# A change to a kernel

A Trainium2 kernel in Tile. Each change is traced through the code before it is run; then its result is given, and at the end why.

## The inputs

From the reference program:

~~~python
D_MODEL = 1024
BATCH = 1
SEQ = 256
DEPTH = 2
GRID_W = 64
CTX_LEN = 256
CHUNK = 128
CONV_W = 5
RMS_EPS = 1e-6
LN_EPS = 1e-5
ROPE_BASE = 10000.0
SSD_HEADS = 16
SSD_HEAD_DIM = 64
SSD_INNER = SSD_HEADS * SSD_HEAD_DIM
SSD_GROUPS = 4
SSD_STATE = 128
SSD_CONV_DIM = SSD_INNER + 2 * SSD_GROUPS * SSD_STATE
RET_HEADS = 4
RET_QK_DIM = 128
RET_V_DIM = 256
RET_QK = RET_HEADS * RET_QK_DIM
RET_V = RET_HEADS * RET_V_DIM
AB_IN_SIZES = (SSD_INNER, SSD_CONV_DIM, SSD_HEADS, RET_QK, RET_QK, RET_V, RET_V)
AB_IN = sum(AB_IN_SIZES)
AB_SPLITS = tuple(sum(AB_IN_SIZES[:i + 1]) for i in range(len(AB_IN_SIZES) - 1))
AB_OUT = SSD_INNER + RET_V
MLSTM_HEADS = 4
MLSTM_INNER = 2 * D_MODEL
MLSTM_HEAD_DIM = MLSTM_INNER // MLSTM_HEADS
QKV_BLOCK = 4
N_QKV_BLOCKS = MLSTM_INNER // QKV_BLOCK
N_GATES = 4 * MLSTM_HEADS
FFN_HIDDEN = -(-(8 * D_MODEL) // (3 * 256)) * 256
N_EVEN = (DEPTH + 1) // 2
N_ODD = DEPTH // 2
kernel_name = 'hybrid_ssd_retention_mlstm_dit'
~~~

The reference program's inputs, by name, type and shape:

~~~text
x: float32 [1, 256, 1024]
c: float32 [1, 1024]
ctx: float32 [1, 256, 1024]
c_ctx: float32 [1024]
ada_w: float32 [2, 1024, 6144]
ada_b: float32 [2, 6144]
norm_mix_w: float32 [2, 1024]
norm_ffn_w: float32 [2, 1024]
ffn_w1: float32 [2, 1024, 2816]
ffn_w3: float32 [2, 1024, 2816]
ffn_w2: float32 [2, 2816, 1024]
ab_in_w: float32 [1, 1024, 6160]
ab_conv_w: float32 [1, 5, 2048]
ab_conv_b: float32 [1, 2048]
ssd_dt_bias_f: float32 [1, 16]
ssd_dt_bias_b: float32 [1, 16]
ssd_a_log_f: float32 [1, 16]
ssd_a_log_b: float32 [1, 16]
ssd_d: float32 [1, 16]
ssd_norm_w: float32 [1, 1024]
ret_logit_f: float32 [1, 4]
ret_logit_b: float32 [1, 4]
ab_out_w: float32 [1, 2048, 1024]
ml_up_w: float32 [1, 1024, 4096]
ml_conv_w: float32 [1, 5, 2048]
ml_conv_b: float32 [1, 2048]
ml_wq: float32 [1, 512, 4, 4]
ml_wk: float32 [1, 512, 4, 4]
ml_wv: float32 [1, 512, 4, 4]
ml_gate_w: float32 [1, 6144, 16]
ml_gate_b: float32 [1, 16]
ml_norm_w: float32 [1, 2048]
ml_skip: float32 [1, 2048]
ml_down_w: float32 [1, 2048, 1024]
final_norm_w: float32 [1024]
~~~

## The kernel

This version passes the check below. Parts that the changes do not touch are left out, as marked.

~~~python
import math
from contextlib import ExitStack
import numpy as np
import concourse.bass as bass
from concourse import mybir
from concourse._compat import with_exitstack
F32 = mybir.dt.float32
F32R = mybir.dt.float32r
AF = mybir.ActivationFunctionType
ALU = mybir.AluOpType
AX = mybir.AxisListType
PSUM = bass.MemoryType.PSUM
DRAM = bass.MemoryType.DRAM
P = 128
D = 1024
KD = 8
T = 512
NCH = 4
# ... lines 19 to 21 left out
RMS_EPS = 1e-6
# ... lines 23 to 28 left out
def host_pack(i):
    a = {k: np.asarray(v) for k, v in i.items()}
    o = {}
    tok = np.concatenate([a["ctx"][0], a["x"][0]], axis=0)
    o["xt"] = np.ascontiguousarray(tok.T.reshape(KD, P, T).transpose(1, 0, 2)).reshape(P, KD * T)
    o["cvec"] = np.concatenate([a["c"][0], a["c_ctx"]])[None]
# ... lines 35 to 41 stand in the diff
    win = []
    s = lambda b, n: slice(b, b + n)
# ... lines 44 to 57 left out
    o["wdt"] = _mtile(w, s(3072, 16), all8)
# ... lines 59 to 87 left out
    cw = a["ab_conv_w"][0].reshape(5, 16, P).transpose(2, 1, 0).reshape(P, 80)
# ... lines 89 to 93 left out
    ], axis=1)
# ... lines 95 to 104 left out
        np.eye(P, dtype=np.float32), tri_u, tri_l,
        (j // 4 == n // 4).astype(np.float32),
    ], axis=1)
# ... lines 108 to 114 left out
        np.concatenate([cc, cc], axis=0), np.concatenate([-ss, ss], axis=0)], axis=1).astype(np.float32)
# ... lines 116 to 133 left out
RC = {"dtb": 0, "alog": 32, "ssdd": 64, "retl": 80, "gb": 88}
NROW = 104
# ... lines 136 to 146 stand in the diff
@with_exitstack
def tile_hybrid(ctx, tc, A, out, dbg=None):
    nc = tc.nc
    V, S, G, TE = nc.vector, nc.scalar, nc.gpsimd, nc.tensor
    sb = ctx.enter_context(tc.tile_pool(name="sb", bufs=1))
    psp = ctx.enter_context(tc.tile_pool(name="psp", bufs=1, space=PSUM))
    l0 = ExitStack()
    pool = [l0.enter_context(tc.tile_pool(name="l0", bufs=1))]
    dr = ctx.enter_context(tc.tile_pool(name="dr", bufs=1, space=DRAM))
    uid = [0]
    def nm(p):
        uid[0] += 1
        return f"{p}_{uid[0]}"
    def const(shape, name, dt=F32, scoped=False):
        return (pool[0] if scoped else sb).tile(list(shape), dt, tag=name, name=name, bufs=1)
# ... lines 162 to 168 stand in the diff
        return psp.tile(list(shape), F32, tag="mm", name=nm("mm"), bufs=4)
    def scps(shape=(P, 512)):
        return psp.tile(list(shape), F32, tag="sc", name=nm("sc"), bufs=4)
    def dump(name, ap):
        if dbg is not None and name in dbg:
            nc.sync.dma_start(out=dbg[name], in_=ap)
    def f32v(t):
        return t.bitcast(F32)
# ... lines 177 to 278 stand in the diff
            for m in range(lo, hi):
                r += [A["f13"][(l * KF + m) * 2], A["f13"][(l * KF + m) * 2 + 1]]
            r += [A["f2"][(l * 3 + pi) * 8 + m] for m in range(KD)]
# ... lines 282 to 289 stand in the diff
        for i, ((lh, ll), (rh, rl)) in enumerate(pairs):
            TE.matmul(o, lhsT=lh, rhs=rh, start=first and i == 0, stop=False)
            TE.matmul(o, lhsT=lh, rhs=rl, start=False, stop=False)
            TE.matmul(o, lhsT=ll, rhs=rh, start=False, stop=last and i == n - 1)
    def wk(w, k, n=P, o=0):
        return tuple(t[:, k * n + o:k * n + o + P] for t in w)
    def cols(hl, sl):
        return tuple(t[:, sl] for t in hl)
    def rstd_a(accs, t0, t1, scale, eps):
        n = t1 - t0
        p0 = scps()
        for t in range(n):
            for i, a in enumerate(accs):
                TE.matmul(p0[:, t:t + 1], lhsT=a[:, (t0 + t) * P:(t0 + t + 1) * P], rhs=ones[:, 0:1],
                          start=i == 0, stop=i == len(accs) - 1)
        r = sb.tile([P, 4], F32, tag="rstd", name=nm("rstd"), bufs=2)
        V.tensor_scalar(out=r[:, :n], in0=p0[:, :n], scalar1=scale, scalar2=eps, op0=ALU.mult, op1=ALU.add)
        tt(G, r[:, :n], r[:, :n], mhalf[:, :n], ALU.pow)
        return r
    def rstd_b(r, n):
        p1 = scps()
        for t in range(n):
            TE.matmul(p1[:, t * P:(t + 1) * P], lhsT=r[:, t:t + 1].to_broadcast([P, P]), rhs=ident,
                      start=True, stop=True)
        return p1
    class Acc:
        def __init__(self, eng):
            self.acc, self.eng, self.tail = s2("acc"), eng, {}
        def add(self, m, sl):
            if m == 0:
                S.activation(self.acc[:, sl], xt[:, m, sl], AF.Square)
                return
            t = s2("sq")
            S.activation(t[:, sl], xt[:, m, sl], AF.Square)
            if m < KD - 1:
                tt(self.eng, self.acc[:, sl], self.acc[:, sl], t[:, sl], ALU.add)
            else:
                self.tail[sl.start] = t
        def parts(self, sl):
            return [self.acc, self.tail[sl.start]]
# ... lines 330 to 343 left out
    def h_chunk(hk, k, rb, am, sh, sl):
        n = sl.stop - sl.start
        xn = s2("xn")
        tt(V, xn[:, sl], xt[:, k, sl], rb[:, :n], ALU.mult)
        if sl.start < 256:
            S.activation(xn[:, CT_], xn[:, CT_], AF.Identity, bias=sh[:, k, 1:2], scale=am[:, k, 1:2])
        if sl.stop > 256:
            V.tensor_scalar(out=xn[:, LT_], in0=xn[:, LT_], scalar1=am[:, k, 0:1], scalar2=sh[:, k, 0:1],
                            op0=ALU.mult, op1=ALU.add)
        H, L = hk(sl)
        S.copy(out=H, in_=xn[:, sl])
        tt(V, L, xn[:, sl], f32v(H), ALU.subtract)
    def log1p_exp_neg_abs(o, x, shape, tag):
        e, r = small(tag + "e", shape, 1), small(tag + "r", shape, 1)
        S.activation(e, x, AF.Abs)
        S.activation(e, e, AF.Exp, scale=-1.0)
        V.tensor_scalar(out=r, in0=e, scalar1=2.0, scalar2=None, op0=ALU.add)
        V.reciprocal(out=r, in_=r)
        tt(V, e, e, r, ALU.mult)
        tt(V, r, e, e, ALU.mult)
        V.tensor_scalar(out=o, in0=r, scalar1=1.0 / 15.0, scalar2=None, op0=ALU.mult)
        for c in (13, 11, 9, 7, 5, 3):
# ... lines 366 to 405 stand in the diff
    wdec = const([P, NCH, 2, 16], "wdec", scoped=True)
    aend = const([P, NCH, 2, 16], "aend", scoped=True)
    scr = dr.tile([NCH, 32, P], F32, tag="scr", name="scr")
# ... lines 409 to 414 stand in the diff
        dtt = small("dtt", [P, NCH, 32], 1)
        S.copy(out=dtt, in_=pdt2)
# ... lines 417 to 422 left out
        V.scalar_tensor_tensor(out=dtf, in0=dtx.rearrange("p a b c -> p (a b c)"), scalar=0.0, in1=dtf,
                               op0=ALU.max, op1=ALU.add)
        ea = small("ea", [P, 32], 1)
        S.activation(ea, rowp[:, RC["alog"]:RC["alog"] + 32], AF.Exp)
        la = small("la", [P, NCH, 32], 1)
# ... lines 428 to 433 stand in the diff
            TE.matmul(pcs[:, d], lhsT=tri, rhs=lav[:, d], start=True, stop=True)
        ptot = scps([P, NCH, 2, 16])
        TE.matmul(ptot, lhsT=ones, rhs=la.rearrange("p a (b c) -> p a b c", b=2), start=True, stop=True)
        V.tensor_copy(out=cs.rearrange("p a b c -> p b a c"), in_=pcs)
        S.activation(ecs, cs, AF.Exp)
        S.activation(aend, ptot, AF.Exp)
# ... lines 440 to 445 stand in the diff
        rows = s2("rows")
        V.tensor_copy(out=rows[0:32, :], in_=prow[0:32, :])
        nc.sync.dma_start(out=scr.rearrange("c h t -> h c t"),
# ... lines 449 to 460 stand in the diff
        V.memset(t[:, :, 258:260], 0.0)
    xpi = [0]
    def conv(psum, wname, bname, t):
        x = xp[xpi[0] % 2]
        xpi[0] += 1
        S.copy(out=x[:, :, 2:258], in_=psum.rearrange("p (a b) -> p a b", a=2))
        o = s2("conv", (P, 2, 256))
        S.activation(o, psum.rearrange("p (a b) -> p a b", a=2), AF.Identity, bias=pc(bname, t),
                     scale=pc(wname, t * 5 + 2))
        for k in (0, 1, 3, 4):
# ... lines 471 to 479 stand in the diff
        for sl in (CT_, LT_) if hs[0].packed else (ALL,):
            mm3(p[:, sl], [(wk(w, k), hs[k](sl)) for k in range(KD)])
        return p
    def projB(hs, evac):
        ws = [wnext(), wnext()]
# ... lines 485 to 509 left out
    comb = {}
    def ssd_decay(g):
        hsl = slice(4 * g, 4 * g + 4)
        for c in range(NCH):
# ... lines 514 to 523 left out
            m = s2("comb", (P, 4, P))
            tt(V, m, e[:, 0], e[:, 1], ALU.add)
            comb[(g, c)] = m
# ... lines 527 to 538 stand in the diff
        zs = s4("zs")
# ... lines 540 to 549 stand in the diff
            for c in range(2):
                for f, X in ((0, X0), (1, X1)):
                    TE.transpose(p[:, c, f * P:(f + 1) * P], X[:, (half * 2 + c) * P:(half * 2 + c + 1) * P], ident)
# ... lines 553 to 557 left out
        S.copy(out=btok, in_=pb)
# ... lines 559 to 562 left out
        S.copy(out=sT, in_=pS)
# ... lines 564 to 580 left out
        st = []
# ... lines 582 to 596 left out
        for c0, srcs in ((0, (((1, 0),), ((0, 0),))), (2, (((0, 1), (1, 2)), ((0, 2), (1, 1))))):
# ... lines 598 to 603 left out
            p2 = [scps([P, 2, 256]) for _ in range(nd)]
# ... lines 605 to 624 left out
        V.tensor_scalar(out=ss, in0=ss, scalar1=1.0 / 256.0, scalar2=RMS_EPS, op0=ALU.mult, op1=ALU.add)
# ... lines 626 to 628 left out
        yield
# ... lines 630 to 647 stand in the diff
        tt(G, raw, raw, rope[:, 0, :].unsqueeze(1).to_broadcast([P, 2, 256]), ALU.mult)
# ... lines 649 to 654 stand in the diff
        ready.update(qk=qk, vt=vt, gs=gs)
        projB(hs, lambda c, p: S.activation(gs[:, c, :], p, AF.Silu))
        ready["g"] = True
# ... lines 658 to 667 left out
        V.tensor_copy(out=dm[:, 2, 128:256], in_=ef[:, 128:256])
        V.tensor_copy(out=dm[:, 3, 0:128], in_=eb[:, 256:384])
        tt(G, dm[:, 3, 128:256], ef[:, 0:128], eb[:, 384:512], ALU.add)
        return dm
    def ret_scan(h, ready):
# ... lines 673 to 694 left out
        for st in range(2):
# ... lines 696 to 708 left out
        V.tensor_scalar(out=rs, in0=mv[:, :, 1], scalar1=LN_EPS, scalar2=None, op0=ALU.add)
# ... lines 710 to 720 left out
    def upd(m, p, gate, sl):
        for half, st in ((CT_, 1), (LT_, 0)):
            if sl.start <= half.start and half.stop <= sl.stop:
                o = half.start - sl.start
                V.scalar_tensor_tensor(out=xt[:, m, half], in0=p[:, o:o + 256], scalar=gate[:, m, st:st + 1],
                                       in1=xt[:, m, half], op0=ALU.mult, op1=ALU.add)
    class NormH:
        def __init__(self, acc, am, sh, packed=False):
            self.acc, self.am, self.sh, self.h, self.r, self.rb = acc, am, sh, h_alloc(packed), {}, {}
        def a(self, sl):
            self.r[sl.start] = rstd_a(self.acc.parts(sl), sl.start // P, sl.stop // P, 1.0 / D, RMS_EPS)
        def b(self, sl):
            self.rb[sl.start] = rstd_b(self.r[sl.start], (sl.stop - sl.start) // P)
        def chunk(self, k, sl):
            h_chunk(self.h[k], k, self.rb[sl.start], self.am, self.sh, sl)
    def tail_tiles(ws, act, gate, acc, nrm, ms):
# ... lines 737 to 743 left out
        for i, m in enumerate(ms):
            one(i, m, LT_)
            if i == 0:
                nrm.a(CT_)
            if i == 2:
# ... lines 749 to 763 stand in the diff
                    nrm.b(LT_)
                    for kk in range(KD):
                        nrm.chunk(kk, LT_)
        return ps
    def out_quarter(q):
        while any(q * 4 + k not in yT for k in range(4)):
            bg.step()
        for mp in range(4 if q < 3 else 2):
            w = wnext()
            for m2 in range(2):
                m = mp * 2 + m2
                p = mmps()
                mm3(p, [(wk(w, k, 256, m2 * P), yT[q * 4 + k]) for k in range(4)])
                upd(m, p, mod[0][2], ALL)
# ... lines 778 to 802 stand in the diff
        tt(V, u[:, :n], u[:, :n], p3, ALU.mult)
# ... lines 804 to 808 left out
        S.copy(out=H, in_=u[:, :n])
        tt(V, L, u[:, :n], f32v(H), ALU.subtract)
        return (H, L)
# ... lines 812 to 817 stand in the diff
                if m < 2:
                    p1, p3 = ps[2 * m], ps[2 * m + 1]
# ... lines 820 to 826 stand in the diff
                p = mmps()
                mm3(p, [(wk(w, k), us[k]) for k in range(nk)])
# ... lines 829 to 888 stand in the diff
    vts, ssb = [], []
    pS = {}
    def ml_post(t, p):
        xmH, xmL = s2x("xmH", dt=F32R), s2x("xmL", dt=F32R)
        xm, xc = conv(p, "mw", "mb", t)
        S.copy(out=xmH, in_=p)
# ... lines 895 to 898 left out
        S.copy(out=xcH, in_=xc)
# ... lines 900 to 906 left out
        S.copy(out=bH, in_=b[:, 0:2, :])
        tt(V, bL, b[:, 0:2, :], f32v(bH), ALU.subtract)
        return xm, (xmH, xmL), (xcH, xcL), b, bH, bL
# ... lines 910 to 916 stand in the diff
                      start=True, stop=True)
        S.copy(out=vts[h][:, :, f * P:(f + 1) * P], in_=pv)
        pk = mmps()
        mm3(pk, [((bH[:, 1, :], bL[:, 1, :]), xcp)])
        kH, kL = s2("kH", dt=F32R), s2("kL", dt=F32R)
        S.activation(kH, pk, AF.Copy, scale=512 ** -0.5)
        V.scalar_tensor_tensor(out=kL, in0=pk, scalar=512 ** -0.5, in1=f32v(kH), op0=ALU.mult, op1=ALU.subtract)
        pq = mmps([P, 256])
        mm3(pq, [((bH[:, 0, :], bL[:, 0, :]), cols(xcp, LT_))])
        qhl = s2("qhl", (P, 2, 256), F32R)
        S.copy(out=qhl[:, 0, :], in_=pq)
# ... lines 928 to 935 stand in the diff
        if f == 0:
            pS[h] = [scps() for _ in range(2)]
# ... lines 938 to 942 left out
        if f == 3:
            row = []
            for it in range(2):
                s = s2("S")
                S.copy(out=s, in_=pS[h][it])
# ... lines 948 to 956 stand in the diff
        if t >= 2:
            ml_scores(t - 2, *qkv.pop(t - 2))
    gates = small("gates", [P, NCH, 2, 2, 4], 1)
    bcum = small("bcum", [P, NCH, 2, 4], 1)
    scr2 = dr.tile([2, 4, T], F32, tag="scr2", name="scr2")
    def gate_chain():
        gsb = s2x("gsb")
        S.copy(out=gsb[0:32, :], in_=pgate[0:32, :])
# ... lines 965 to 969 left out
        S.copy(out=gt, in_=pg2)
        gv = gates.rearrange("p a b c d -> p a (b c d)")
# ... lines 972 to 975 left out
        V.tensor_copy(out=fg, in_=gates[:, :, :, 1, :])
        lf = small("lf", [P, NCH, 2, 4], 1)
        log1p_exp_neg_abs(lf, fg, [P, NCH, 2, 4], "lfl")
        lfl, fgl = lf.rearrange("p a b c -> p (a b c)"), fg.rearrange("p a b c -> p (a b c)")
# ... lines 980 to 992 stand in the diff
        pu = scps()
        for c in range(NCH):
            TE.transpose(pu[0:8, c * P:(c + 1) * P], ug[:, c].rearrange("p a b -> p (a b)"), ident)
        us = s2x("us")
# ... lines 997 to 1003 stand in the diff
        nc.sync.dma_start(out=mmask[i], in_=A["mmask"][:, i * T:(i + 1) * T])
    def ml_head(h):
        ur = [s2x("urow") for _ in range(2)]
# ... lines 1007 to 1009 left out
        for it in range(2):
            negm = small("negm", [P, 2], 2)
# ... lines 1012 to 1018 stand in the diff
                V.scalar_tensor_tensor(out=e, in0=e, scalar=1.0, in1=ssb[h][it], op0=ALU.mult, op1=ALU.mult,
                                       accum_out=den[:, d:d + 1])
                pm.append(e)
# ... lines 1022 to 1025 left out
            tt(V, rr, rr, den, ALU.max)
            V.reciprocal(out=rr, in_=rr)
# ... lines 1028 to 1035 stand in the diff
            for c in range(NCH):
                TE.transpose(pp[:, c, :], pms[it][:, c * P:(c + 1) * P], ident)
# ... lines 1038 to 1042 left out
        for it in range(2):
# ... lines 1044 to 1050 left out
            rs = small("rsm", [P, 1], 2)
            V.tensor_scalar(out=rs, in0=mv[:, 1:2], scalar1=LN_EPS, scalar2=None, op0=ALU.add)
            tt(G, rs, rs, mhalf[:, 0:1], ALU.pow)
# ... lines 1054 to 1060 stand in the diff
            for ff in range(2):
                f = f2 * 2 + ff
                for it in range(2):
                    TE.transpose(p[:, ff, it * P:(it + 1) * P], ys[it][:, f * P:(f + 1) * P], ident)
            for ff in range(2):
                t = h * 4 + f2 * 2 + ff
# ... lines 1067 to 1073 stand in the diff
                ml[t] = (hl[:, 0, :], hl[:, 1, :])
# ... lines 1075 to 1128 stand in the diff
        t = s2("hHL", (P, 2, 256), F32R)
        h2.append((t[:, 0, :], t[:, 1, :]))
    ws = [wnext(4 - i) for i in range(4)]
    rb = rstd_b(rstd_a(acc4.parts(LT_), 2, 4, 1.0 / D, RMS_EPS), 2)
    ps = [mmps([P, 256]) for _ in range(4)]
# ... lines 1134 to 1136 left out
        V.tensor_scalar(out=xn, in0=xn, scalar1=affn[1][:, k, 0:1], scalar2=mod[1][3][:, k, 0:1],
                        op0=ALU.mult, op1=ALU.add)
        S.copy(out=h2[k][0], in_=xn)
# ... lines 1140 to 1146 left out
        mm3(p, [(wk(w, k), h2[k]) for k in range(KD)])
        return p
    for pi, (lo, hi) in enumerate(FPARTS):
# ... lines 1150 to 1160 left out
    rb = rstd_b(rstd_a(acc5.parts(LT_), 2, 4, 1.0 / D, RMS_EPS), 2)
    for m in range(KD):
        o = s2("fin")[:, :256]
        V.scalar_tensor_tensor(out=o, in0=xt[:, m, LT_], scalar=pc("nfin", m), in1=rb[:, :256], op0=ALU.mult,
                               op1=ALU.mult)
# ... lines 1166 to 1182 left out
~~~

## The check

Each version is built for the chip and then run in the instruction-level simulator with its race detector on. The run must end, and the outputs must be finite and agree with the reference within bounds. A version can fail by a data race, a semaphore race, a deadlock, NaN or inf, wrong values, a read of memory that it has not written, or a refusal by the build. The simulator fills memory that was never written with NaN and refuses most reads of bytes that still belong to an earlier tile. Tile gives a tile its slot at its first write; tiles of one tag take their slots in the order in which the code first writes them, while other ready work may be reordered; a deadlock over slots is found when the kernel is built.

## Change 1, to the kernel above

~~~diff
--- before.py
+++ after.py
@@ -35,7 +35,11 @@
     ada = [a["ada_w"][l].T.reshape(48, P, D) for l in range(2)]
     ws = np.arange(48)
     first = np.stack([ws[:8], ws[8:16]], axis=1).reshape(-1)
-    o["ada0"] = np.ascontiguousarray(ada[0][np.concatenate([first, ws[16:]])])
+    o["ada0"] = ada[0][16:]
+    aw = a["ada_w"][0].reshape(KD, P, 6, KD, P)
+    o["adaf"] = np.ascontiguousarray(aw[:, :, :2].transpose(3, 1, 0, 2, 4)).reshape(KD, P, 2, 1024)
+    o["cfeat"] = np.ascontiguousarray(
+        np.stack([a["c"][0], a["c_ctx"]], axis=1).reshape(KD, P, 2).transpose(1, 0, 2)).reshape(P, 2 * KD)
     o["ada1"] = np.ascontiguousarray(ada[1][np.concatenate([first, ws[16:]])])
     w = a["ab_in_w"][0]
     all8 = range(8)
@@ -136,11 +140,12 @@
 class _Bg:
     def __init__(self):
         self.gens = []
-    def add(self, gen):
-        self.gens.append(gen)
+    def add(self, gen, first=False):
+        self.gens.insert(0 if first else len(self.gens), gen)
     def step(self, n=1):
         for _ in range(n):
-            self.gens = [g for g in self.gens if next(g, self) is not self]
+            gens, self.gens = self.gens, []
+            self.gens = [g for g in gens if next(g, self) is not self] + self.gens
     def drain(self):
         while self.gens:
             self.step()
@@ -162,7 +167,7 @@
     def s2(p="s2", shape=(P, 512), dt=F32):
         return sb.tile(list(shape), dt, tag="s2", name=nm(p), bufs=36)
     def s4(p, shape=(P, NCH, 256)):
-        return pool[0].tile(list(shape), F32, tag="s4", name=nm(p), bufs=7)
+        return pool[0].tile(list(shape), F32, tag="s4", name=nm(p), bufs=8)
     def small(p, shape, bufs=2, dt=F32):
         return pool[0].tile(list(shape), dt, tag="sm_" + p, name=nm(p), bufs=bufs)
     def mmps(shape=(P, 512)):
@@ -177,102 +182,130 @@
     def tt(eng, o, a, b, op):
         eng.tensor_tensor(out=o, in0=a, in1=b, op=op)
     bg = _Bg()
+    ctx.enter_context(tc.manual_schedule(engines={mybir.EngineType.SP}))
     CT_, LT_, ALL = slice(0, 256), slice(256, 512), slice(0, 512)
     prm = const([P, NPRM], "prm")
     rowp = const([P, NROW], "rowp")
     cst = const([P, 4 * P], "cst")
     xt = const([P, KD, T], "xt")
     cbc = const([P, 2, D], "cbc", scoped=True)
-    crow = s4("crow", (P, 1024))
-    for st in range(2):
-        nc.sync.dma_start(out=crow[32 * st:32 * st + 1, :], in_=A["cvec"][:, st * D:(st + 1) * D])
     xin = A["xt"].rearrange("p (a b) -> p a b", a=KD)
-    for k in range(0, KD, 2):
-        nc.sync.dma_start(out=xt[:, k:k + 2, :], in_=xin[:, k:k + 2, :])
-    nc.sync.dma_start(out=cst, in_=A["cst"])
-    nc.sync.dma_start(out=prm, in_=A["prm"])
-    nc.sync.dma_start(out=rowp, in_=A["rowp"][0].partition_broadcast(P))
+    cfeat = const([P, KD, 2], "cfeat", scoped=True)
+    nc.sync.dma_start(out=cfeat, in_=A["cfeat"].rearrange("p (a b) -> p a b", a=KD))
+    S.activation(cfeat, cfeat, AF.Silu)
     ident, triu, tril = cst[:, 0:128], cst[:, 128:256], cst[:, 256:384]
     bmask = cst[:, 384:512]
     ones = const([P, P], "ones")
     V.memset(ones, 1.0)
     mhalf = const([P, 4], "mhalf")
     V.memset(mhalf, -0.5)
-    for st in range(2):
-        pc_ = [scps() for _ in range(2)]
-        for h in range(2):
-            TE.matmul(pc_[h], lhsT=ones[32 * st:32 * st + 1, :], rhs=crow[32 * st:32 * st + 1, h * 512:(h + 1) * 512],
-                      start=True, stop=True)
-            S.activation(cbc[:, st, h * 512:(h + 1) * 512], pc_[h], AF.Silu)
     def pc(name, k, n=1):
         return prm[:, PC[name] + k:PC[name] + k + n]
     mod = [[const([P, KD, 2], f"mod{l}{c}") for c in range(6)] for l in range(2)]
     amix = [const([P, KD, 2], f"amix{l}") for l in range(2)]
     affn = [const([P, KD, 2], f"affn{l}") for l in range(2)]
     def ada_steps(l):
-        order = [(k % 2, k // 2) for k in range(16)] + [(c, k) for c in range(2, 6) for k in range(KD)]
+        order = [(k % 2, k // 2) for k in range(16)] if l == 1 else []
+        order += [(c, k) for c in range(2, 6) for k in range(KD)]
         for n, (c, k) in enumerate(order):
             streams = (0,) if (l == 1 and c >= 2) else (0, 1)
             raw = pool[0].tile([P, D], F32, tag="adaraw", name=nm("ada"), bufs=2)
             nc.sync.dma_start(out=raw, in_=A[f"ada{l}"][n])
             for st in streams:
-                acc = mod[l][c][:, k, st:st + 1]
-                if l == 0 and c < 2 and st == 1:
-                    pr = s4("adap", (P, D))
-                    tt(G, pr, raw, cbc[:, st, :], ALU.mult)
-                    S.activation(pr, pr, AF.Identity, accum_out=acc)
-                else:
-                    junk = pool[0].tile([P, D], mybir.dt.bfloat16, tag="adajunk", name=nm("junk"), bufs=1)
-                    V.scalar_tensor_tensor(out=junk, in0=raw, scalar=1.0, in1=cbc[:, st, :], op0=ALU.mult,
-                                           op1=ALU.mult, accum_out=acc)
+                junk = pool[0].tile([P, D], mybir.dt.bfloat16, tag="adajunk", name=nm("junk"), bufs=1)
+                V.scalar_tensor_tensor(out=junk, in0=raw, scalar=1.0, in1=cbc[:, st, :], op0=ALU.mult,
+                                       op1=ALU.mult, accum_out=mod[l][c][:, k, st:st + 1])
             if c < 2:
                 mod_fin(l, c, k, 1, len(streams))
             elif k == KD - 1:
                 mod_fin(l, c, 0, KD, len(streams))
             yield (c, k)
-    def mod_fin(l, c, k, n, ns):
+    def ada_load(k):
+        ts = []
+        for i in range(2):
+            t = s4("adaf", (P, 4, 256))
+            nc.sync.dma_start(out=t, in_=A["adaf"][k, :, i, :].rearrange("p (a b) -> p a b", a=4))
+            ts.append(t)
+        return ts
+    def ada_rows(ts):
+        p = scps()
+        for kk in range(KD):
+            TE.matmul(p[0:2, 0:256], lhsT=cfeat[:, kk, :], rhs=ts[kk // 4][:, kk % 4, :], start=kk == 0,
+                      stop=kk == KD - 1)
+        row = s2("arow")
+        S.copy(out=row[0:2, 0:256], in_=p[0:2, 0:256])
+        return p, row
+    def ada_cols(k, p, row):
+        for c in range(2):
+            TE.transpose(p[:, 256 + 2 * c:258 + 2 * c], row[0:2, c * P:(c + 1) * P], ident[0:2, 0:2])
+        for c in range(2):
+            mod_fin(0, c, k, 1, 2, p[:, 256 + 2 * c:258 + 2 * c].unsqueeze(1))
+    def cbc_make():
+        crow = s4("crow", (P, 1024))
+        for st in range(2):
+            nc.sync.dma_start(out=crow[32 * st:32 * st + 1, :], in_=A["cvec"][:, st * D:(st + 1) * D])
+        for st in range(2):
+            for h in range(2):
+                p = scps()
+                TE.matmul(p, lhsT=ones[32 * st:32 * st + 1, :], rhs=crow[32 * st:32 * st + 1, h * 512:(h + 1) * 512],
+                          start=True, stop=True)
+                S.activation(cbc[:, st, h * 512:(h + 1) * 512], p, AF.Silu)
+    def mod_fin(l, c, k, n, ns, src=None):
         m = mod[l][c][:, k:k + n, :ns]
         b = pc("adab", l * 48 + c * 8 + k, n).unsqueeze(2).to_broadcast([P, n, ns])
-        tt(V, m, m, b, ALU.add)
+        tt(V, m, m if src is None else src, b, ALU.add)
         if c in (1, 4):
             w = pc("nmix" if c == 1 else "nffn", l * 8 + k, n).unsqueeze(2).to_broadcast([P, n, ns])
             dst = (amix if c == 1 else affn)[l][:, k:k + n, :ns]
             V.scalar_tensor_tensor(out=dst, in0=m, scalar=1.0, in1=w, op0=ALU.add, op1=ALU.mult)
-    adagen = [None]
-    adadone = [0]
-    def ada(n=1, upto=99):
-        while n > 0 and adagen[0] is not None and adadone[0] < upto:
-            n -= 1
-            if next(adagen[0], None) is None:
-                adagen[0] = None
+    def ada_all():
+        yield from ada_steps(0)
+        yield from ada_steps(1)
+    adagen = ada_all()
+    adadone, adaquota = [0], [0.0]
+    def ada(n, upto=80):
+        adaquota[0] = min(adaquota[0] + n, upto)
+        while adadone[0] + 1 <= adaquota[0]:
+            next(adagen, None)
             adadone[0] += 1
     plan = []
     wready = []
     wpos = [0]
-    def wprep():
+    wraws = []
+    def wload():
         if wpos[0] >= len(plan):
             return
-        ap = plan[wpos[0]]
+        raw = sb.tile([P, 1024], F32, tag="wraw", name=nm("wraw"), bufs=3)
+        nc.sync.dma_start(out=raw, in_=plan[wpos[0]])
         wpos[0] += 1
-        raw = sb.tile([P, 1024], F32, tag="wraw", name=nm("wraw"), bufs=3)
-        nc.sync.dma_start(out=raw, in_=ap)
+        wraws.append(raw)
+    def wprep():
+        if not wraws:
+            wload()
+        if not wraws:
+            return
+        raw = wraws.pop(0)
         H = sb.tile([P, 1024], F32R, tag="wH", name=nm("wH"), bufs=4)
         L = sb.tile([P, 1024], F32R, tag="wL", name=nm("wL"), bufs=4)
         S.copy(out=H, in_=raw)
         tt(V, L, raw, f32v(H), ALU.subtract)
         wready.append((H, L))
     def wnext(ahead=3):
-        while len(wready) < ahead and wpos[0] < len(plan):
+        while len(wready) < ahead and (wraws or wpos[0] < len(plan)):
             wprep()
+        while len(wraws) < 2 and wpos[0] < len(plan):
+            wload()
         return wready.pop(0)
-    UNITS = [("G", 0), ("G", 1), ("G", 2), ("O", 0), ("G", 3), ("R", 0), ("O", 1), ("R", 1), ("R", 2), ("R", 3),
-             ("O", 2), ("O", 3)]
+    UNITS = [("R", 0), ("R", 1), ("G", 0), ("O", 2), ("G", 1), ("R", 2), ("O", 0), ("G", 2), ("G", 3), ("R", 3),
+             ("O", 1), ("O", 3)]
+    DECAY = {("O", 2): 1, ("R", 2): 2, ("G", 2): 3}
+    plan += [A["win"][24 + k] for k in (0, 1, 6, 7)]
     for kind, n in UNITS:
         if kind == "O":
             plan += [A["wout"][n * 4 + k] for k in range(4)]
         else:
             b = (n if kind == "G" else 4 + n) * 6
-            plan += [A["win"][b + k] for k in range(6)]
+            plan += [A["win"][b + k] for k in range(2 if kind == "R" and n < 2 else 0, 6)]
     def plan_ffn(l):
         r = []
         for pi, (lo, hi) in enumerate(FPARTS):
@@ -282,8 +315,7 @@
         return r
     plan += plan_ffn(0)
     plan += [A["wup"][m] for m in range(32)]
-    plan += [A["wdn"][q * 4 + mp] for q in range(4) for mp in range(2)]
-    plan += [A["wdn"][q * 4 + mp] for mp in range(2, 4) for q in range(4)]
+    plan += [A["wdn"][n] for n in range(16)]
     plan += plan_ffn(1)
     def mm3(o, pairs, first=True, last=True):
         n = len(pairs)
@@ -366,40 +398,57 @@
             V.scalar_tensor_tensor(out=o, in0=o, scalar=1.0 / c, in1=r, op0=ALU.add, op1=ALU.mult)
         V.scalar_tensor_tensor(out=o, in0=o, scalar=1.0, in1=e, op0=ALU.add, op1=ALU.mult)
         V.tensor_scalar(out=o, in0=o, scalar1=2.0, scalar2=None, op0=ALU.mult)
+    ridx = const([P, 2, T], "ridx", scoped=True)
+    rope = const([P, 2, 256], "rope", scoped=True)
+    lg = const([P, 8], "lg", scoped=True)
+    at = [ada_load(0), ada_load(1)]
+    for k in range(0, KD, 2):
+        nc.sync.dma_start(out=xt[:, k:k + 2, :], in_=xin[:, k:k + 2, :])
+    nc.sync.dma_start(out=cst, in_=A["cst"])
+    nc.sync.dma_start(out=prm, in_=A["prm"])
+    ars = [ada_rows(at.pop(0)) for _ in range(2)]
     accs = Acc(V)
     for m in range(KD):
         accs.add(m, ALL)
-    adagen[0] = ada_steps(0)
-    ada(2)
-    rb = rstd_b(rstd_a(accs.parts(ALL), 0, 4, 1.0 / D, RMS_EPS), 4)
     wdt_raw = const([P, KD, 16], "wdt_raw", scoped=True)
     nc.sync.dma_start(out=wdt_raw, in_=A["wdt"].rearrange("p (a b) -> p a b", a=KD))
+    nc.sync.dma_start(out=rowp, in_=A["rowp"][0].partition_broadcast(P))
+    ra = rstd_a(accs.parts(ALL), 0, 4, 1.0 / D, RMS_EPS)
+    rb = rstd_b(ra, 4)
+    ada_cols(0, *ars[0])
+    ada_cols(1, *ars[1])
     wdt = const([P, KD, 32], "wdt", F32R, scoped=True)
     S.copy(out=wdt[:, :, 0:16], in_=wdt_raw)
     tt(V, wdt[:, :, 16:32], wdt_raw, f32v(wdt)[:, :, 0:16], ALU.subtract)
+    rl = rowp[:, RC["retl"]:RC["retl"] + 8]
+    log1p_exp_neg_abs(lg, rl, [P, 8], "lgl")
+    V.scalar_tensor_tensor(out=lg, in0=rl, scalar=0.0, in1=lg, op0=ALU.min, op1=ALU.subtract)
     hs = h_alloc()
     w4, p4 = [], [mmps() for _ in range(4)]
     pdt = scps()
     for k in range(KD):
-        h_chunk(hs[k], k, rb, amix[0], mod[0][0], ALL)
         if k < 4:
             wprep()
             w4.append(wready.pop(0))
-        ada(2, 16)
-        for j in range(min(k, 4) if k < 4 else 4):
-            pass
-        if k >= 3:
-            for kk in (range(4) if k == 3 else (k,)):
-                TE.matmul(pdt[0:32, :], lhsT=wdt[:, kk, :], rhs=hs[kk](ALL)[0], start=kk == 0, stop=False)
-                TE.matmul(pdt[0:16, :], lhsT=wdt[:, kk, 0:16], rhs=hs[kk](ALL)[1], start=False, stop=kk == KD - 1)
-                for j in range(4):
-                    mm3(p4[j], [(wk(w4[j], kk), hs[kk](ALL))], kk == 0, kk == KD - 1)
+        elif k < 7:
+            wload()
+        if k + 2 < KD:
+            at.append(ada_load(k + 2))
+        h_chunk(hs[k], k, rb, amix[0], mod[0][0], ALL)
+        if k + 2 < KD:
+            ar = ada_rows(at.pop(0))
+        TE.matmul(pdt[0:32, :], lhsT=wdt[:, k, :], rhs=hs[k](ALL)[0], start=k == 0, stop=False)
+        TE.matmul(pdt[0:16, :], lhsT=wdt[:, k, 0:16], rhs=hs[k](ALL)[1], start=False, stop=k == KD - 1)
+        for j, w in enumerate(w4):
+            for kk in range(k + 1) if j == k else (k,):
+                mm3(p4[j], [(wk(w, kk), hs[kk](ALL))], kk == 0, kk == KD - 1)
+        if k + 2 < KD:
+            ada_cols(k + 2, *ar)
+    nc.sync.dma_start(out=rope, in_=A["rope"].rearrange("p (a b) -> p a b", a=2))
+    nc.sync.dma_start(out=ridx, in_=A["ridx"].rearrange("p (a b) -> p a b", a=2))
     if dbg is not None and "h0" in dbg:
         for k in range(KD):
             nc.sync.dma_start(out=dbg["h0"][k], in_=f32v(hs[k](ALL)[0]))
-    ridx = const([P, 2, T], "ridx", scoped=True)
-    rope = const([P, 2, 256], "rope", scoped=True)
-    lg = const([P, 8], "lg", scoped=True)
     dt = const([P, NCH, 2, 16], "dt", scoped=True)
     cs = const([P, NCH, 2, 16], "cs", scoped=True)
     ecs = const([P, NCH, 2, 16], "ecs", scoped=True)
@@ -409,6 +458,8 @@
     def dt_chain():
         dts = s2("dts")
         S.copy(out=dts[0:32, :], in_=pdt[0:32, :])
+        cbc_make()
+        yield
         pdt2 = scps([P, NCH, 32])
         for c in range(NCH):
             TE.transpose(pdt2[:, c, :], dts[0:32, c * P:(c + 1) * P], ident[0:32, 0:32])
@@ -428,6 +479,7 @@
         V.scalar_tensor_tensor(out=la, in0=dt.rearrange("p a b c -> p a (b c)"), scalar=-1.0,
                                in1=ea.unsqueeze(1).to_broadcast([P, NCH, 32]), op0=ALU.mult, op1=ALU.mult)
         yield
+        yield
         pcs = scps([P, 2, NCH, 16])
         lav = la.rearrange("p a (b c) -> p b a c", b=2)
         for d, tri in ((0, triu), (1, tril)):
@@ -440,6 +492,7 @@
         tt(V, wdec, ptot, cs, ALU.subtract)
         S.activation(wdec, wdec, AF.Exp)
         tt(V, wdec, wdec, dt, ALU.mult)
+        yield
         prow = scps()
         for c in range(NCH):
             TE.transpose(prow[0:32, c * P:(c + 1) * P], cs[:, c].rearrange("p a b -> p (a b)"), ident)
@@ -449,12 +502,7 @@
                           in_=rows[0:32, :].rearrange("p (c t) -> p c t", c=NCH))
         dump("dt", dt.rearrange("p a b c -> p (a b c)"))
         dump("cs", cs.rearrange("p a b c -> p (a b c)"))
-        yield
-        nc.sync.dma_start(out=ridx, in_=A["ridx"].rearrange("p (a b) -> p a b", a=2))
-        nc.sync.dma_start(out=rope, in_=A["rope"].rearrange("p (a b) -> p a b", a=2))
-        rl = rowp[:, RC["retl"]:RC["retl"] + 8]
-        log1p_exp_neg_abs(lg, rl, [P, 8], "lgl")
-        V.scalar_tensor_tensor(out=lg, in0=rl, scalar=0.0, in1=lg, op0=ALU.min, op1=ALU.subtract)
+        bg.add(ssd_decay(0))
     xp = [const([P, 2, 260], f"xp{i}") for i in range(2)]
     for t in xp:
         V.memset(t[:, :, 0:2], 0.0)
@@ -471,9 +519,10 @@
             V.scalar_tensor_tensor(out=o, in0=x[:, :, k:k + 256], scalar=pc(wname, t * 5 + k), in1=o,
                                    op0=ALU.mult, op1=ALU.add)
         return x, o
+    rate = [0.0]
     def slot():
         bg.step()
-        ada(1, 40)
+        ada(rate[0], 24)
     def projA(hs):
         w = wnext()
         p = mmps()
@@ -527,12 +576,9 @@
             yield
             yield
     def ssd_proj(g):
-        if g + 1 < 4:
-            bg.add(ssd_decay(g + 1))
         fs = []
-        for n, t in enumerate((8 + g, 12 + g, 2 * g, 2 * g + 1)):
-            p = p4[n] if g == 0 else projA(hs)
-            _, o = conv(p, "cw", "cb", t)
+        for t in (8 + g, 12 + g, 2 * g, 2 * g + 1):
+            _, o = conv(projA(hs), "cw", "cb", t)
             S.activation(o, o, AF.Silu)
             fs.append(o.rearrange("p a b -> p (a b)"))
             slot()
@@ -540,10 +586,12 @@
         def ev(c, p):
             S.activation(zs[:, c, :], p, AF.Silu)
         projB(hs, ev)
-        bg.add(ssd_scan(g, fs, zs))
+        bg.add(ssd_scan(g, fs, zs), True)
     def ssd_scan(g, fs, zs):
         BT, CT, X0, X1 = fs
         hsl = slice(4 * g, 4 * g + 4)
+        while (g, 3) not in comb:
+            yield
         xtok = s4("xtok")
         for half in range(2):
             p = scps([P, 2, 256])
@@ -630,18 +678,15 @@
         yield
         to_feat(y, (2 * g, 2 * g + 1), (pc("ssdn", 2 * g), pc("ssdn", 2 * g + 1)))
         yield
-    def ret_proj(h):
-        ready = {}
-        bg.add(ret_scan(h, ready))
+    def ret_qk(ps):
         qk = []
         raw = s2("qkraw", (P, 2, 256))
         for n, sc in ((0, 1.0), (1, 128 ** -0.5)):
-            p = projA(hs)
+            p = ps[n]()
             t = s2("qT")
             S.activation(t[:, CT_], p[:, CT_], AF.Copy, scale=sc)
             S.activation(raw[:, n, :], p[:, LT_], AF.Copy, scale=sc)
             qk.append(t)
-            slot()
         sw = s2("qksw", (P, 2, 256))
         nc.sync.dma_start(out=sw[0:64], in_=raw[64:128])
         nc.sync.dma_start(out=sw[64:128], in_=raw[0:64])
@@ -649,6 +694,15 @@
         tt(V, sw, sw, rope[:, 1, :].unsqueeze(1).to_broadcast([P, 2, 256]), ALU.mult)
         for n in range(2):
             tt(V, qk[n][:, LT_], raw[:, n, :], sw[:, n, :], ALU.add)
+        return qk
+    def ret_proj(h, pre=None):
+        ready = {}
+        bg.add(ret_scan(h, ready), True)
+        def pa():
+            p = projA(hs)
+            slot()
+            return p
+        qk = ret_qk((pa, pa)) if pre is None else pre
         vt = s4("vt")
         gs = s4("gs")
         projB(hs, lambda c, p: S.copy(out=vt[:, c, :], in_=p))
@@ -749,15 +803,15 @@
                 nrm.b(CT_)
         for k in range(KD):
             nrm.chunk(k, CT_)
-    def head_tiles(nrm, n, extra=None):
+            if k < 2:
+                wprep()
+    def head_tiles(nrm, n):
         ws = [wnext(4) for _ in range(n)]
         ps = [mmps() for _ in range(n)]
         for sl in (CT_, LT_):
             for k in range(KD):
                 for w, p in zip(ws, ps):
                     mm3(p[:, sl], [(wk(w, k), nrm.h[k](sl))], k == 0, k == KD - 1)
-                if extra is not None:
-                    next(extra, None)
                 if sl is CT_ and k == 2:
                     nrm.a(LT_)
                 if sl is CT_ and k == 5:
@@ -778,25 +832,60 @@
                 if q == 3:
                     acc2.add(m, ALL)
                 slot()
+    pre = [ret_qk((lambda: p4[2 * h], lambda: p4[2 * h + 1])) for h in range(2)]
     bg.add(dt_chain())
-    bg.step(2)
-    bg.add(ssd_decay(0))
     for kind, n in UNITS:
+        rate[0] = 0.4
+        if (kind, n) in DECAY:
+            bg.add(ssd_decay(DECAY[(kind, n)]))
         if (kind, n) == ("O", 3):
             bg.drain()
             acc2 = Acc(G)
         if kind == "G":
             ssd_proj(n)
         elif kind == "R":
-            ret_proj(n)
+            ret_proj(n, pre[n] if n < 2 else None)
         else:
             out_quarter(n)
-    ada(99, 40)
+    ada(99, 24)
     nrm = NormH(acc2, affn[0], mod[0][3])
     w2 = [wnext(), wnext()]
     tail_tiles([[wk(w2[i // 2], k, 256, (i % 2) * P) for k in range(4)] for i in range(4)],
                [yT[12 + k] for k in range(4)], mod[0][2], acc2, nrm, range(4, 8))
     dump("x1", xt.rearrange("p a b -> p (a b)"))
+    def s2x(p, shape=(P, 512), dt=F32):
+        return pool[0].tile(list(shape), dt, tag="s2x", name=nm(p), bufs=10)
+    bm4 = bmask.rearrange("p (a b) -> p a b", b=4).unsqueeze(1).to_broadcast([P, 3, 32, 4])
+    bdc = s2("bdc", (P, 16, 6, 4))
+    ghl = []
+    def build_bd(t, tr):
+        o = small("bd", [P, 3, P], 2)
+        tt(G, o.rearrange("p a (b c) -> p a b c", c=4),
+           bdc[:, t, 3 * tr:3 * tr + 3, :].unsqueeze(2).to_broadcast([P, 3, 32, 4]), bm4, ALU.mult)
+        return o
+    def gate_fold():
+        ada(99, 80)
+        l0.close()
+        pool[0] = ctx.enter_context(tc.tile_pool(name="l1", bufs=1))
+        nc.sync.dma_start(out=bdc, in_=A["bd"].rearrange("p (a b c) -> p a b c", a=16, b=6))
+        gws = [s2x("gw", (P, 24, 16)) for _ in range(2)]
+        for i in range(2):
+            nc.sync.dma_start(out=gws[i], in_=A["gw"].rearrange("p (a b) -> p a b", a=48)[:, i * 24:(i + 1) * 24, :])
+        g = pool[0].tile([P, 2, 16, 32], F32R, tag="ghl", name="ghl", bufs=1)
+        ghl.append(g)
+        yield
+        gfold = s2x("gfold", (P, 2, 16, 16))
+        pg = scps([P, 2, 16, 16])
+        for t in range(16):
+            b = build_bd(t, 1)
+            gq, gk, gv = (gws[i // 24][:, i % 24, :] for i in (t, 16 + t, 32 + t))
+            TE.matmul(pg[:, 0, t, :], lhsT=b[:, 0, :], rhs=gq, start=True, stop=False)
+            TE.matmul(pg[:, 0, t, :], lhsT=b[:, 1, :], rhs=gk, start=False, stop=True)
+            TE.matmul(pg[:, 1, t, :], lhsT=b[:, 2, :], rhs=gv, start=True, stop=True)
+            yield
+        S.copy(out=gfold, in_=pg)
+        S.copy(out=g[:, :, :, 0:16], in_=gfold)
+        tt(V, g[:, :, :, 16:32], gfold, f32v(g)[:, :, :, 0:16], ALU.subtract)
     def ffn_act(p1, p3, n, lat_only):
         u = s2("u")
         S.activation(u[:, :n], p1, AF.Silu)
@@ -812,6 +901,13 @@
     def ffn0(nrm, acc_next, nrm_next):
         ps = head_tiles(nrm, 4)
         h2 = nrm.h
+        fold = gate_fold()
+        def step(pi):
+            if pi < 2:
+                ada(1.75, 80)
+            else:
+                for _ in range(2):
+                    next(fold, None)
         for pi, (lo, hi) in enumerate(FPARTS):
             us = []
             for m in range(lo, hi):
@@ -820,7 +916,7 @@
                 else:
                     p1, p3 = projA(h2), projA(h2)
                 us.append(ffn_act(p1, p3, 512, False))
-                ada(2)
+                step(pi)
             nk = hi - lo
             for m in range(KD if pi < 2 else 4):
                 w = wnext()
@@ -829,60 +925,17 @@
                 upd(m, p, mod[0][5], ALL)
                 if pi == 2:
                     acc_next.add(m, ALL)
-                ada()
+                step(pi)
+        for _ in fold:
+            pass
         ws = [wnext(4 - i) for i in range(4)]
         nn = nrm_next()
         tail_tiles([[wk(w, k) for k in range(nk)] for w in ws], us, mod[0][5], acc_next, nn, range(4, 8))
         return nn
-    adagen.append(None)
-    ada1 = ada_steps(1)
-    rest0 = adagen[0]
-    def chain_ada():
-        while True:
-            r = next(rest0, None)
-            if r is None:
-                break
-            yield r
-        yield from ada1
-    adagen[0] = chain_ada()
-    adadone[0] = 0
     acc3 = Acc(G)
-    nrm1 = ffn0(nrm, acc3, lambda: (ada(99), NormH(acc3, amix[1], mod[1][0], True))[1])
+    nrm1 = ffn0(nrm, acc3, lambda: NormH(acc3, amix[1], mod[1][0], True))
     dump("x2", xt.rearrange("p a b -> p (a b)"))
-    l0.close()
-    l1 = ctx.enter_context(tc.tile_pool(name="l1", bufs=1))
-    pool[0] = l1
-    def s2x(p, shape=(P, 512), dt=F32):
-        return l1.tile(list(shape), dt, tag="s2x", name=nm(p), bufs=10)
-    bdc = s2("bdc", (P, 16, 6, 4))
-    nc.sync.dma_start(out=bdc, in_=A["bd"].rearrange("p (a b c) -> p a b c", a=16, b=6))
-    gws = [s2x("gw", (P, 24, 16)) for _ in range(2)]
-    for i in range(2):
-        nc.sync.dma_start(out=gws[i], in_=A["gw"].rearrange("p (a b) -> p a b", a=48)[:, i * 24:(i + 1) * 24, :])
-    bm4 = bmask.rearrange("p (a b) -> p a b", b=4).unsqueeze(1).to_broadcast([P, 3, 32, 4])
-    def build_bd(t, tr):
-        o = small("bd", [P, 3, P], 2)
-        tt(G, o.rearrange("p a (b c) -> p a b c", c=4),
-           bdc[:, t, 3 * tr:3 * tr + 3, :].unsqueeze(2).to_broadcast([P, 3, 32, 4]), bm4, ALU.mult)
-        return o
-    ghl = l1.tile([P, 2, 16, 32], F32R, tag="ghl", name="ghl", bufs=1)
-    def gate_fold():
-        gfold = s2x("gfold", (P, 2, 16, 16))
-        pg = scps([P, 2, 16, 16])
-        for t in range(16):
-            b = build_bd(t, 1)
-            gq, gk, gv = (gws[i // 24][:, i % 24, :] for i in (t, 16 + t, 32 + t))
-            TE.matmul(pg[:, 0, t, :], lhsT=b[:, 0, :], rhs=gq, start=True, stop=False)
-            TE.matmul(pg[:, 0, t, :], lhsT=b[:, 1, :], rhs=gk, start=False, stop=True)
-            TE.matmul(pg[:, 1, t, :], lhsT=b[:, 2, :], rhs=gv, start=True, stop=True)
-            yield
-        S.copy(out=gfold, in_=pg)
-        S.copy(out=ghl[:, :, :, 0:16], in_=gfold)
-        tt(V, ghl[:, :, :, 16:32], gfold, f32v(ghl)[:, :, :, 0:16], ALU.subtract)
-    fold = gate_fold()
-    p2 = head_tiles(nrm1, 2, fold)
-    for _ in fold:
-        pass
+    p2 = head_tiles(nrm1, 2)
     hs1 = nrm1.h
     pgate = scps()
     xcl = [None] * 8
@@ -910,7 +963,7 @@
     def ml_qkv(t, xm, xmp, xcp, b, bH, bL):
         h, f = divmod(t, 4)
         if f == 0:
-            vts.append(l1.tile([P, NCH, 512], F32, tag="v8", name=nm("v8"), bufs=4))
+            vts.append(pool[0].tile([P, NCH, 512], F32, tag="v8", name=nm("v8"), bufs=4))
         pv = mmps([P, NCH, P])
         for c in range(NCH):
             TE.matmul(pv[:, c, :], lhsT=xm[:, c // 2, 2 + (c % 2) * P:2 + (c % 2 + 1) * P], rhs=b[:, 2, :],
@@ -928,8 +981,8 @@
         tt(V, qhl[:, 1, :], pq, f32v(qhl)[:, 0, :], ALU.subtract)
         for n, (xh, xl) in enumerate((xmp, xcp)):
             s = 1 - n
-            TE.matmul(pgate[0:32, :], lhsT=ghl[:, s, t, :], rhs=xh, start=t == 0 and n == 0, stop=False)
-            TE.matmul(pgate[0:16, :], lhsT=ghl[:, s, t, 0:16], rhs=xl, start=False, stop=t == 15 and n == 1)
+            TE.matmul(pgate[0:32, :], lhsT=ghl[0][:, s, t, :], rhs=xh, start=t == 0 and n == 0, stop=False)
+            TE.matmul(pgate[0:16, :], lhsT=ghl[0][:, s, t, 0:16], rhs=xl, start=False, stop=t == 15 and n == 1)
         return qhl, (kH, kL)
     def ml_scores(t, qhl, kp):
         h, f = divmod(t, 4)
@@ -948,9 +1001,10 @@
                 row.append(s)
             ssb.append(row)
     post, qkv = {}, {}
+    p2 += [projA(hs1) for _ in range(2)]
     for t in range(18):
         if t < 16:
-            p = p2[t] if t < 2 else projA(hs1)
+            p = p2[t] if t < 4 else projA(hs1)
             post[t] = ml_post(t, p)
         if 1 <= t <= 16:
             qkv[t - 1] = ml_qkv(t - 1, *post.pop(t - 1))
@@ -980,13 +1034,19 @@
         V.scalar_tensor_tensor(out=lfl, in0=fgl, scalar=0.0, in1=lfl, op0=ALU.min, op1=ALU.subtract)
         yield
         yield
-        pbc = scps([P, NCH, 2, 4])
-        for d, (tri, order) in enumerate(((triu, (0, 1, 2, 3)), (tril, (1, 0, 3, 2)))):
-            for n, c in enumerate(order):
-                for m in range(n + 1):
-                    TE.matmul(pbc[:, c, d, :], lhsT=tri if m == n else ones, rhs=lf[:, order[m], d, :],
-                              start=m == 0, stop=m == n)
-        S.copy(out=bcum, in_=pbc)
+        pbc = scps([P, 2, 2, NCH, 4])
+        lfd = lf.rearrange("p a b c -> p b a c")
+        for d, tri in enumerate((triu, tril)):
+            TE.matmul(pbc[:, 0, d], lhsT=tri, rhs=lfd[:, d], start=True, stop=True)
+        TE.matmul(pbc[:, 1], lhsT=ones, rhs=lfd, start=True, stop=True)
+        tot = small("tot", [P, 2, NCH, 4], 1)
+        S.copy(out=tot, in_=pbc[:, 1])
+        V.tensor_copy(out=bcum.rearrange("p a b c -> p b a c"), in_=pbc[:, 0])
+        for d, order in enumerate(((0, 1, 2, 3), (1, 0, 3, 2))):
+            for n in (1, 2):
+                tt(V, tot[:, d, order[n], :], tot[:, d, order[n], :], tot[:, d, order[n - 1], :], ALU.add)
+            for n in (1, 2, 3):
+                tt(V, bcum[:, order[n], d, :], bcum[:, order[n], d, :], tot[:, d, order[n - 1], :], ALU.add)
         ug = small("ug", [P, NCH, 2, 4], 1)
         tt(V, ug, gates[:, :, :, 0, :], bcum, ALU.subtract)
         yield
@@ -997,7 +1057,7 @@
         S.copy(out=us[0:8, :], in_=pu[0:8, :])
         nc.sync.dma_start(out=scr2.rearrange("a b c -> (a b) c"), in_=us[0:8, :])
         yield
-    zl = [None] * 8
+    zl = [xt[:, t, CT_] if t < 8 else None for t in range(16)]
     ml = {}
     mmask = [s2x("mmask") for _ in range(4)]
     for i in range(4):
@@ -1012,7 +1072,7 @@
             den = small("den", [P, 2], 2)
             pm = []
             for d in range(2):
-                e = s2("earg")
+                e = s2x("earg")
                 V.tensor_tensor_reduce(out=e, in0=ur[d], in1=mmask[it * 2 + d], scale=-1.0, scalar=0.0,
                                        op0=ALU.add, op1=ALU.min, accum_out=negm[:, d:d + 1])
                 S.activation(e, e, AF.Exp, bias=negm[:, d:d + 1], scale=-1.0)
@@ -1028,8 +1088,7 @@
             V.tensor_scalar(out=pm[0], in0=pm[0], scalar1=rr[:, 0:1], scalar2=None, op0=ALU.mult)
             V.scalar_tensor_tensor(out=pm[1], in0=pm[1], scalar=rr[:, 1:2], in1=pm[0], op0=ALU.mult, op1=ALU.add)
             pms.append(pm[1])
-            yield
-            yield
+        yield
         pts = []
         for it in range(2):
             pp = scps([P, NCH, P])
@@ -1054,7 +1113,6 @@
             y = s2("ymt")
             V.tensor_scalar(out=y, in0=py, scalar1=mv[:, 0:1], scalar2=rs, op0=ALU.subtract, op1=ALU.mult)
             ys.append(y)
-            yield
         yield
         for f2 in range(2):
             p = scps([P, 2, 256])
@@ -1067,7 +1125,7 @@
                 yo = s2("yo")[:, 0:256]
                 V.scalar_tensor_tensor(out=yo, in0=p[:, ff, :], scalar=pc("mln", t), in1=xcl[t // 2][:, t % 2, :],
                                        op0=ALU.mult, op1=ALU.add)
-                tt(V, yo, yo, zl[t // 2][:, t % 2, :], ALU.mult)
+                tt(V, yo, yo, zl[t], ALU.mult)
                 hl = s2("yHL", (P, 2, 256), F32R)
                 S.copy(out=hl[:, 0, :], in_=yo)
                 tt(G, hl[:, 1, :], yo, f32v(hl)[:, 0, :], ALU.subtract)
@@ -1075,54 +1133,54 @@
         yield
     hl1 = [hp(LT_) for hp in hs1]
     chain = gate_chain()
-    def ml_heads():
-        for _ in chain:
-            yield
-        for h in range(4):
-            run.append(ml_head(h))
-            yield
-            yield
-            yield
-            yield
-    run = []
-    def step_heads():
-        live = [g for g in run if next(g, bg) is not bg]
-        run[:] = live
-    starter = ml_heads()
-    started = [True]
-    def hstep():
-        step_heads()
-        if started[0] and next(starter, bg) is bg:
-            started[0] = False
-    for t in range(16):
+    run = [ml_head(h) for h in range(4)]
+    ps = []
+    def stage(h):
+        next(run[h], None)
+    def ztile(t):
         w = wnext()
         p = mmps([P, 256])
         mm3(p, [(wk(w, k), hl1[k]) for k in range(KD)])
-        if t % 2 == 0:
-            zl[t // 2] = s2("zl", (P, 2, 256))
-        S.activation(zl[t // 2][:, t % 2, :], p, AF.Silu)
-        hstep()
-    acc4 = Acc(G)
-    ps = [mmps([P, 256]) for _ in range(4)]
-    for q in range(4):
-        while (q * 4 + 3) not in ml:
-            hstep()
-        for mp in range(2):
+        if t >= 8 and t % 2 == 0:
+            z2 = s2("zl", (P, 2, 256))
+            zp.append(z2)
+            zl[t], zl[t + 1] = z2[:, 0, :], z2[:, 1, :]
+        S.copy(out=zl[t], in_=p)
+    zp = [xt[:, 0:4, CT_], xt[:, 4:8, CT_]]
+    def zsilu():
+        for z in zp:
+            S.activation(z, z, AF.Silu)
+        zp.clear()
+    def down(q, mps=range(4)):
+        for mp in mps:
+            if q == 0:
+                ps.append(mmps([P, 2, 256]))
             w = wnext()
             for m2 in range(2):
-                mm3(ps[mp * 2 + m2], [(wk(w, k, 256, m2 * P), ml[q * 4 + k]) for k in range(4)], q == 0, q == 3)
-            hstep()
-    for m in range(4):
-        upd(m, ps[m], mod[1][2], LT_)
-        acc4.add(m, LT_)
-    for mp in range(2):
-        ws = [wnext(4 - i) for i in range(4)]
-        for m2 in range(2):
-            m = 4 + mp * 2 + m2
-            p = mmps([P, 256])
-            mm3(p, [(wk(ws[k // 4], k % 4, 256, m2 * P), ml[k]) for k in range(16)])
-            upd(m, p, mod[1][2], LT_)
-            acc4.add(m, LT_)
+                mm3(ps[mp][:, m2, :], [(wk(w, k, 256, m2 * P), ml[q * 4 + k]) for k in range(4)], q == 0 and m2 == 0,
+                    q == 3 and m2 == 1)
+            for m2 in range(2 if q == 3 else 0):
+                upd(mp * 2 + m2, ps[mp][:, m2, :], mod[1][2], LT_)
+                acc4.add(mp * 2 + m2, LT_)
+    acc4 = Acc(G)
+    after = {5: (0,), 7: (0,), 8: (0,), 9: (1,), 11: (0,), 12: (1,), 13: (1,), 14: (2,), 15: (1,)}
+    for t in range(16):
+        ztile(t)
+        next(chain, None)
+        for h in after.get(t, ()):
+            stage(h)
+        if t in (8, 15):
+            zsilu()
+    down(0)
+    for h in (2, 2, 3):
+        stage(h)
+    down(1)
+    for h in (2, 3, 3):
+        stage(h)
+    down(2, range(3))
+    stage(3)
+    down(2, range(3, 4))
+    down(3)
     dump("x3", xt.rearrange("p a b -> p (a b)"))
     h2 = []
     for k in range(KD):
~~~

### Trace

**Step 1. Hunks.**
- host_pack: `ada0` shrinks to 32 tiles; `adaf` and `cfeat` are new inputs.
- `_Bg`: front insert; a step detaches the generator list first.
- Pool `s4`: 7 to 8 slots.
- Setup: SP gets a manual schedule; the first adaLN chunks go through `ada_load`/`ada_rows`/`ada_cols` (tag `sc`); `cbc_make` comes later; `ada` becomes a quota.
- Weights: `wload` split from `wprep`; UNITS and plan reordered, DECAY added.
- First projection: retention heads 0 and 1 in `p4`; rope and ridx moved.
- `dt_chain`: yields, `cbc_make`, `bg.add(ssd_decay(0))`.
- `slot`, `ssd_proj`, `ssd_scan`, `ret_qk`, `ret_proj`: order and waits.
- `tail_tiles`: two `wprep`; `head_tiles`: no extra generator.
- `gate_fold` now runs inside `ffn0` and closes `l0` there.
- `gate_chain`: cumulative sums by tile totals (`pbc`, `tot`).
- mLSTM: `zl` in `xt[:, t, CT_]` for t < 8, `earg` in `s2x`, explicit stages, batched `zsilu`, `down` with two outputs in one bank.

**Step 2. adaf layout.** `reshape(KD, P, 6, KD, P)` indexes (kk, p, c, k, j). After `[:, :, :2].transpose(3, 1, 0, 2, 4)` it is (k, p, kk, c, j), 2048 values per partition in two halves of 1024. Half i holds kk = 4i..4i+3, each with 256 values (c, j). `ts[kk // 4][:, kk % 4, :]` takes exactly that. `cfeat` is (p, kk, stream) and is passed through Silu. Row columns c*128.. hold chunk c, so the values are right.

**Step 3. Do the transposes into the same bank spoil the row result?** Row sums occupy `p[0:2, 0:256]` and are copied to `row` before `TE.transpose(p[:, 256 + 2 * c:...])` reads `row`. Start clears bits, not data, as the Trainium skill's PSUM page has it, and nothing accumulates there later. `mod_fin` then has one PSUM input beside SBUF ones. Closed by the `S.copy(out=row...)`.

**Step 4. First loop.** `ars` supplies k = 0 and 1. At k = 0 `ada_cols(2)` is traced, at k = 5 `ada_cols(7)`; each `h_chunk(k)` for k >= 2 follows its `mod_fin` by two trips. `sc` slots: `pdt` and `rb` stay held, two circulate for `ada_rows`. For j == k, `range(k + 1)` catches up, so group j starts at kk = 0 and ends at kk = 7.

**Step 5. Is adaLN output 2 ready before the first `upd`?** `(O, 2)` follows R0, R1, G0. Gate `mod[0][2]` needs 8 steps at 0.4 per slot, i.e. 20 slots. `ssd_proj` shows 4 itself; how many `projB` gives is in lines left out. With one per token chunk the count is 8 + 8 + 8 = 24, quota 9.6. The deciding lines are not printed, so nothing is claimed against it. `cbc_make` is in the first segment of `dt_chain`, and `slot` steps `bg` before `ada`, so `cbc` is written first.

**Step 6. Background order.** `gens, self.gens = self.gens, []` keeps a generator added during a step, since `+ self.gens` is evaluated after the comprehension. `ssd_scan` yields until `(g, 3) in comb`; decays 0 to 3 are each added no later than the unit that needs them. No endless loop is visible.

**Step 7. ada in ffn0.** The quota begins at 24. `mod[0][5]` needs 32: part 0 makes 1.75 per m, so an eight-wide part gives 38 before the first `upd`. `gate_fold` runs `ada(99, 80)` before `l0.close()`, so `cbc` and `adaraw` have no later use. The new `s2x` tiles come from the new pool.

**Step 8. SP in program order.** Does a blocked load starve its own release? In `head_tiles` the fifth H tile waits for head matmuls, and a later `wload` waits for that copy. Those matmuls read normalized chunks made from SBUF, with no later SP transfer in their chain. No cycle shows in the printed lines.

**Step 9. `down`.** For q = 0, m2 = 0 the first matmul has start set and clears the bits of the entire bank. m2 = 1 writes columns 256..511 with start unset, finds clear bits and overwrites, then accumulates. For q = 1..3 no start is set, so both halves add. The PSUM page allows precisely this for disjoint columns.

**Step 10. `gate_chain`.** For d = 0, totals 1 and 2 become prefix sums, and tiles 1, 2, 3 gain the previous prefix. For d = 1 the order (1, 0, 3, 2) does the same. This equals the old nested matmuls.

**Step 11. z tiles, by hand.** Before the loop `zp = [xt[:, 0:4, CT_], xt[:, 4:8, CT_]]`. The context half of `xt` has no later reader in the printed code.
- t = 0..7: `S.copy(out=zl[t], in_=p)` fills `xt[:, t, CT_]`; `zp` stays at length 2.
- t = 8: `if t >= 8 and t % 2 == 0` makes `z2 = s2("zl", (P, 2, 256))`, `zp.append(z2)`, and sets `zl[8] = z2[:, 0, :]`, `zl[9] = z2[:, 1, :]`. The copy writes `zl[8]` only: 1 KiB of the 2 KiB per partition.

**Step 12. When does `zsilu` run?** `if t in (8, 15): zsilu()` follows `ztile(8)`. `zp` then holds three entries, the third being `z2`. `S.activation(z, z, AF.Silu)` on it reads all 512 values per partition. Who has written `z2[:, 1, :]`? Only `ztile(9)` does, one trip later. Could the scheduler put that copy first? It comes after the activation in the code and overlaps its read and write, so it is held behind it. The activation therefore reads 256 columns of an `s2` slot that this tile never wrote; they belong to an earlier holder of the slot or were never filled.

**Step 13. The aftermath.** `zp.clear()` drops `z2`. At t = 9 the raw projection lands in `zl[9]`. At t = 15 `zp` holds only the tiles for 10/11, 12/13 and 14/15, so `zl[9]` never gets its Silu. `tt(V, yo, yo, zl[t], ALU.mult)` for t = 9 would then use an ungated value: finite but wrong, and met later.

**Step 14. Remaining.** `s2x` in `ml_head`: four masks, two `urow`, at most three or four `earg`, within 10. Each head gets four `stage` calls; lines 1007 to 1009 and 1038 to 1042 are left out, so the yield count is open. The `s4` growth of 4 KiB cannot be totalled from the printed lines.

**Step 15. Weighing.** The half-written `z2` read is certain on every schedule and precedes the missing Silu's use. Space and slot questions stay open without a printed line against them. The forecast is a refused read of unwritten bytes at the `zsilu` call of t = 8.

Verdict before the run: it reads memory that it has not written, or goes out of bounds (chance of passing: 3 in 100).

### Result

The version read memory that it had not written, or went out of bounds.

~~~text
RuntimeError: Attempt to read data for sbuf tensor zl_1759_10014 (id: 1422) accessed memory that's potentially conflicting with
  - kL_1657_9430 (line 168, id: 1344)
~~~

## Trying a fix

Steps 11 and 12 found this fault: `zl_1759_10014` is the `z2` that `zsilu` reads at t = 8. `kL_1657_9430`, allocated through line 168, is the earlier `s2` holder of the bytes. The first batch must run when `zp` holds only finished tiles; t = 7 supplies that.

~~~diff
--- before.py
+++ after.py
@@ -1170,5 +1170,5 @@
         for h in after.get(t, ()):
             stage(h)
-        if t in (8, 15):
+        if t in (7, 15):
             zsilu()
     down(0)
~~~

After t = 7 the list holds only the two `xt` groups, all eight tiles written. After t = 15 it holds four `s2` pairs, both halves written, so `zl[9]` also gets its Silu, and every tile gets exactly one. Head 0's last stage, at t = 11, comes later, as does head 2's. No tile is added. The remaining risk is a hidden fault, such as the left-out yields in `ml_head` or wrong values. Chance of passing: 88 in 100.

The patched version passed the check.

The pass confirms that the first `zsilu` call at t = 7 removes the refused read and that the outputs stay within bounds; the patched version was not run on a chip. The patch cures the fault, and the same line gives tile 9 its Silu. It keeps the batching and gives up nothing of the change.

## Why change 1 failed

The deciding rule, refusal of a read of bytes that still belong to an earlier tile, comes from the check. Before the change, `S.activation(zl[t // 2][:, t % 2, :], p, AF.Silu)` wrote each half straight from its own product, so no instruction there read a pair that was half written.

On a chip (not run) the stale read alone would be overwritten by the copy of tile 9, but `zp.clear()` has dropped the pair, so tile 9 would multiply `yo` without Silu: wrong output by the code.

The trace in hindsight. Steps 11 and 12 decided it, and what they say of `z2` holds: 256 of 512 columns written, then a read of the whole tile before `ztile(9)`. Step 11's sentence that the context half of `xt` has no later reader in the printed code passes over `dump("x3", ...)`, which reads all of `xt` when `dbg` asks for it. Step 8's phrase that the normalized chunks are made from SBUF is inexact: `h_chunk` also reads `rb`, which `rstd_b` leaves in PSUM. Recounted and right: four `stage` calls per head, 38 from 24 plus 8 times 1.75, and three pairs left in `zp` at t = 15. The second fault, step 13's tile 9 without Silu, is absent from the patched version. That version's pass also settles, for the simulator, the doubts that the trace left open: whether output 2 is ready in step 5, the order of SP's loads in step 8, and the `s2x` use, yield count and `s4` space in step 14.

To carry over. When per-tile operations are batched over a list of wider buffers, check at each flush trip that every buffer in the list is fully written, and that clearing the list drops none whose second half is still to come.
